# A change to a kernel

A Trainium2 kernel in raw Bass. Each change is traced through the code before it is run; then its result is given, and at the end why.

## The inputs

From the reference program:

~~~python
D_MODEL = 1024
BATCH = 1
SEQ = 256
DEPTH = 4
CTX_LEN = 256
GRID_W = 64
N_MIXERS = 3
EPS = 1e-6
NA_HEADS = 16
NA_HEAD_DIM = D_MODEL // NA_HEADS
NA_KH = 8
NA_KW = 16
NA_SCALE = NA_HEAD_DIM ** -0.5
RET_HEADS = 4
RET_QK_DIM = D_MODEL // RET_HEADS
RET_V_DIM = 2 * D_MODEL // RET_HEADS
RET_CHUNK = 128
ROPE_BASE = 10000.0
CONV_WIDTH = 31
FFN_HIDDEN = 2816
FFN_CONV_WIDTH = 3
N_NA_LAYERS = (DEPTH + 2) // 3
N_RET_LAYERS = (DEPTH + 1) // 3
N_CONV_LAYERS = DEPTH // 3
kernel_name = 'hybrid_na_retnet_conformer_dit'
F32 = jnp.float32
_drawn_inputs = setup_inputs
def setup_inputs(seed: int = 0) -> dict:
    key = jax.random.key(seed)
    ks = iter(jax.random.split(key, 48))
    D = D_MODEL
    def nrm(shape, scale):
        return jax.random.normal(next(ks), shape, F32) * scale
    base_logit = jnp.log(jnp.power(2.0, 5.0 + jnp.arange(RET_HEADS, dtype=F32)) - 1.0)
    return {
        'x': nrm((BATCH, SEQ, D), 1.0),
        'c': nrm((BATCH, D), 1.0),
        'ctx': nrm((BATCH, CTX_LEN, D), 1.0),
        'c_ctx': nrm((D,), 1.0),
        'ada_w': nrm((DEPTH, D, 6 * D), D ** -0.5),
        'ada_b': nrm((DEPTH, 6 * D), 0.02),
        'norm_mix': 1.0 + nrm((DEPTH, D), 0.1),
        'norm_ffn': 1.0 + nrm((DEPTH, D), 0.1),
        'na_w_qkv': nrm((N_NA_LAYERS, D, 3 * D), D ** -0.5),
        'na_w_o': nrm((N_NA_LAYERS, D, D), D ** -0.5),
        'na_q_gain': 1.0 + nrm((N_NA_LAYERS, NA_HEAD_DIM), 0.1),
        'na_k_gain': 1.0 + nrm((N_NA_LAYERS, NA_HEAD_DIM), 0.1),
        'na_rpb': nrm((N_NA_LAYERS, NA_HEADS, 2 * NA_KH - 1, 2 * NA_KW - 1), 0.1),
        'ret_w_q': nrm((N_RET_LAYERS, D, RET_HEADS * RET_QK_DIM), D ** -0.5),
        'ret_w_k': nrm((N_RET_LAYERS, D, RET_HEADS * RET_QK_DIM), D ** -0.5),
        'ret_w_v': nrm((N_RET_LAYERS, D, RET_HEADS * RET_V_DIM), D ** -0.5),
        'ret_w_g': nrm((N_RET_LAYERS, D, RET_HEADS * RET_V_DIM), D ** -0.5),
        'ret_w_o': nrm((N_RET_LAYERS, RET_HEADS * RET_V_DIM, D), (RET_HEADS * RET_V_DIM) ** -0.5),
        'ret_gn_gain': 1.0 + nrm((N_RET_LAYERS, RET_HEADS * RET_V_DIM), 0.1),
        'ret_decay_logit': base_logit + nrm((N_RET_LAYERS, 2, RET_HEADS), 0.1),
        'cv_w_pw1': nrm((N_CONV_LAYERS, D, 2 * D), D ** -0.5),
        'cv_b_pw1': nrm((N_CONV_LAYERS, 2 * D), 0.02),
        'cv_w_dw': nrm((N_CONV_LAYERS, CONV_WIDTH, D), CONV_WIDTH ** -0.5),
        'cv_b_dw': nrm((N_CONV_LAYERS, D), 0.02),
        'cv_ln_g': 1.0 + nrm((N_CONV_LAYERS, D), 0.1),
        'cv_ln_b': nrm((N_CONV_LAYERS, D), 0.02),
        'cv_w_pw2': nrm((N_CONV_LAYERS, D, D), D ** -0.5),
        'cv_b_pw2': nrm((N_CONV_LAYERS, D), 0.02),
        'ffn_w_up': nrm((DEPTH, D, 2 * FFN_HIDDEN), D ** -0.5),
        'ffn_w_dw': nrm((DEPTH, FFN_CONV_WIDTH, FFN_HIDDEN), FFN_CONV_WIDTH ** -0.5),
        'ffn_b_dw': nrm((DEPTH, FFN_HIDDEN), 0.02),
        'ffn_w_down': nrm((DEPTH, FFN_HIDDEN, D), FFN_HIDDEN ** -0.5),
    }
def setup_inputs(seed=0):
    import zlib
    import numpy as np
    out = dict(_drawn_inputs(seed))
    spreads = {}
    factors = {'na_q_gain': 4.091,
     'na_k_gain': 4.361,
     'na_rpb': 8.0,
     'cv_b_pw1': 8.0,
     'cv_b_dw': 8.0,
     'cv_ln_b': 8.0,
     'cv_b_pw2': 6.909,
     'ffn_b_dw': 3.375}
    for name, (base, spread) in spreads.items():
        noise = np.random.default_rng([zlib.crc32(name.encode()), seed]).standard_normal(out[name].shape)
        drawn = base * np.exp(spread * noise) if base else spread * noise
        out[name] = __import__('jax').numpy.asarray(drawn.astype(out[name].dtype))
    for name, factor in factors.items():
        out[name] = (out[name] * factor).astype(out[name].dtype)
    return out
~~~

## The kernel

This version passes the check below. Parts that the changes do not touch are left out, as marked.

~~~python
from contextlib import ExitStack
import numpy as np
import concourse.bass as bass
from concourse import mybir
F32 = mybir.dt.float32
F32R = mybir.dt.float32r
ALU = mybir.AluOpType
ACT = mybir.ActivationFunctionType
AX = mybir.AxisListType.X
P = 128
D = 1024
C = D // P
CTX = 256
SEQ = 256
T = CTX + SEQ
TB = T // P
DEPTH = 4
GRID_W = 64
EPS = 1e-6
ALL = slice(0, T)
CT = slice(0, CTX)
XT = slice(CTX, T)
NA_HEADS = 16
# ... lines 24 to 29 left out
RET_HEADS = 4
RET_QK = D // RET_HEADS
# ... lines 32 to 42 left out
GROUP = 8 * P
# ... lines 44 to 50 left out
class Step:
    def __init__(self, first, per=0, i=0):
        self.first, self.per, self.i = first, per, i
        self.slot = first % SLOTS
        self.n = first + per * i
        self.lap = first // SLOTS + (per // SLOTS) * i
    def ahead(self, k):
        return Step(self.first + k, self.per, self.i)
# ... lines 59 to 94 left out
        self.last = layer == DEPTH - 1
# ... lines 96 to 98 left out
        self.u0 = 8 * C if self.last else 0
        self.wide0 = 4 * C if self.last else 0
        per = 2 * len(self.blocks)
        self.ends = {n: (n // per, 0 if n % 8 == 3 and not self.last else 1) for n in range(3, self.n, 4)}
# ... lines 103 to 112 left out
def bodies(engine, count, unroll=False):
    if unroll:
        yield from range(count)
    else:
        with engine.Fori(0, count) as i:
            yield i
def peeled(engine, count):
    yield 0, True
    if count > 1:
        with engine.Fori(1, count) as i:
            yield i, False
def build(nc, x, ada, weights, ada_in, ada_bias, gain, na_gain, rpb, na_mask, rope, decay, dist, gn_gain,
# ... lines 125 to 127 left out
    with ctx:
        def sb(name, shape, dt=F32):
            return ctx.enter_context(nc.sbuf_tensor(name, shape, dt))
        def sem(name):
            return ctx.enter_context(nc.semaphore(name))
        X = sb("X", [P, C, T])
        Hhi = sb("Hhi", [P, C, T], F32R)
        Hlo = sb("Hlo", [P, C, T], F32R)
# ... lines 136 to 139 left out
        hb = sb("hb", [P, 2, T])
        total = sb("total", [P, T])
        square = sb("square", [P, 2, T])
        root = sb("root", [P, T])
# ... lines 144 to 146 left out
        rows = sb("rows", [P, 512])
        mod = sb("mod", [P, 2, 6 * C, 2])
        scale = sb("scale", [P, 2, C, 2])
        cfull = sb("cfull", [P, C, 2])
        csilu = sb("csilu", [P, C, QUAD])
        bias_ada = sb("bias_ada", [P, DEPTH, 6 * C])
        gains = sb("gains", [P, DEPTH, 2, C])
        qk_gain = sb("qk_gain", [P, 2, 2])
        mask = sb("mask", [P, GRID_W])
        cos_sin = sb("cos_sin", [P, 2, SEQ])
        logit = sb("logit", [P, 2 * RET_HEADS])
        small = sb("small", [P, 3, 2 * RET_HEADS])
        log_gamma = sb("log_gamma", [P, 2 * RET_HEADS])
        gn = sb("gn", [P, RET_VC])
        cvb = sb("cvb", [P, 6, C])
        cvf = sb("cvf", [P, C, CONV_W])
        fff = sb("fff", [P, DEPTH, FC, 4])
        one = sb("one", [P, P])
        one_head = sb("one_head", [P, P])
        ident = sb("ident", [P, P])
# ... lines 167 to 174 stand in the diff
        def region(*tensors):
            with ExitStack() as stack:
                return [stack.enter_context(nc.sbuf_tensor(n, s, dt)) for n, s, dt in tensors]
        RING = 2 * FC * T
        cv = hb
        ada_raw, = region(("ada_raw", [P, 16, GROUP], F32))
        Ghi, Glo = region(("Ghi", [P, FC, T], F32R), ("Glo", [P, FC, T], F32R))
        _, ada_ring = region(("ring_skip", [P, RING], F32), ("ada_ring", [P, 4, GROUP], F32))
        QK, V, rel, wide_pT = region(
            ("QK", [P, 2 * C, T], F32), ("V", [P, TB, D], F32), ("rel", [P, NA_HEADS, 6, GRID_W], F32),
            ("wide_pT", [P, 2, 2, TB, CTX], F32))
        _, narrow_pT = region(
            ("narrow_skip", [P, 2 * C * T + TB * D + NA_HEADS * 6 * GRID_W + 2 * TB * CTX], F32),
            ("narrow_pT", [P, 2, 2, CTX], F32))
        _, rel_in = region(("na_qk", [P, 2 * C * T], F32), ("rel_in", [P, NA_HEADS // 2 * 6, GRID_W], F32))
        _, na_sq, na_root = region(("na_skip", [P, 2 * C * T + TB * D + NA_HEADS * 6 * GRID_W], F32),
                                   ("na_sq", [P, 2, T], F32), ("na_root", [P, 4, T], F32))
        QKr, Vr, On, decay_t = region(
            ("QKr", [P, 2 * C, T], F32), ("Vr", [P, TB, 2 * D], F32), ("On", [P, TB, 2 * D], F32),
            ("decay_t", [P, 2, DIST_W], F32))
# ... lines 195 to 203 stand in the diff
            ("glu_s", [P, 2, T], F32), ("Dhi", [P, 2, PE_TAPS, P], F32R), ("Dlo", [P, 2, PE_TAPS, P], F32R),
            ("w_hi", [P, C, PE_TAPS], F32R), ("w_lo", [P, C, PE_TAPS], F32R), ("one_d", [P, P], F32))
        bank = [ctx.enter_context(nc.psum_tensor(f"bank{b}", [P, 512], F32)) for b in range(8)]
        first_ada = [sem(f"first_ada{s}") for s in range(16)]
        ada_loaded = [sem(f"ada_loaded{s}") for s in range(4)]
# ... lines 209 to 216 left out
        tile_free = sem("tile_free")
# ... lines 218 to 246 left out
        exped = sem("exped")
        p_turned = sem("p_turned")
# ... lines 249 to 251 left out
        inverted = sem("inverted")
        p_scaled = sem("p_scaled")
# ... lines 254 to 256 left out
        mask_made = sem("mask_made")
        ret_scored = sem("ret_scored")
        weighted = sem("weighted")
        ret_out = sem("ret_out")
# ... lines 261 to 294 left out
        FREE0 = 4
# ... lines 296 to 325 left out
        block = ctx.enter_context(nc.Block())
        @block.sync
        def _(sp):
# ... lines 329 to 376 left out
            sp.wait_ge(tile_free, FREE0 + last["down_tile"] + C)
# ... lines 378 to 380 left out
        def _(pool):
            g = nc.gpsimd
            def clear_total(r, tok):
                if r:
                    pool.wait_ge(norm_summed, upto(r - 1, XT))
                g.memset(total[:, tok], 0.0).then_inc(sum_step, 1)
            def add_square(r, nth, c, tok):
                g.tensor_tensor(square[:, c % 2, tok], X[:, c, tok], X[:, c, tok], ALU.mult).then_inc(sum_step, 1)
                pool.wait_ge(sum_step, sum_first(r) + 2 + 2 * nth)
                g.tensor_tensor(total[:, tok], total[:, tok], square[:, c % 2, tok], ALU.add).then_inc(sum_step, 1)
            def after_residual(r, tile0, tok):
                clear_total(r, tok)
                whole = C - 1 - (HALVED[r] == 2)
                for c in range(whole):
                    pool.wait_ge(tile_free, FREE0 + tile0 + 1 + c)
                    add_square(r, c, c, tok)
                if whole == C - 2:
                    pool.wait_ge(ctx_added, ctx_first(r) + 1)
                    add_square(r, whole, whole, CT)
                    pool.wait_ge(tile_free, FREE0 + tile0 + 1 + whole)
                    add_square(r, whole + 1, whole, XT)
            def pairs_staged(layer):
# ... lines 403 to 406 left out
                some = NA_HEADS // 2
                for half in range(2):
                    if half:
                        pool.wait_ge(rel_ready, 2 * j + 1)
                    for par in range(2):
                        for a in range(6):
                            at = (j * NA_HEADS + some * half) * RPB_H * RPB_W + (a + 5 - par) * RPB_W - 48
                            src = bass.AP(rpb.tensor, at, [[1, GRID_W], [RPB_H * RPB_W, some], [1, GRID_W]])
                            dst = rel_in[:, :, :].rearrange("p (h a) k -> p h a k", a=6)
                            g.dma_start(dst[64 * par:64 * par + 64, :, a, :], src).then_inc(rel_loaded, 16)
# ... lines 417 to 419 left out
                    g.tensor_tensor(rel[:, some * half:some * (half + 1), :, :].rearrange("p h a k -> p (h a) k"),
                                    rel_in[:, :, ::-1],
                                    mask[:, None, :].to_broadcast([P, some * 6, GRID_W]), ALU.add)\
                        .then_inc(rel_ready, 1)
                pool.wait_ge(rel_ready, 2 * j + 2)
# ... lines 425 to 433 stand in the diff
            clear_total(0, ALL)
            for c in range(C - 1):
                add_square(0, c, c, ALL)
            for layer, p in enumerate(layers):
                r = 2 * layer
                if layer % 3 == 0:
                    pairs_staged(layer)
                    out_tile = p["mix_tile"] + 24
                elif layer % 3 == 1:
                    def add(dst, a0, b0):
                        return g.tensor_tensor(dst, decay_t[:, 0, a0:a0 + CTX], decay_t[:, 1, b0:b0 + CTX], ALU.add)
                    for h in range(RET_HEADS):
                        if h:
                            pool.wait_ge(mask_made, 6 * h)
                        else:
                            pool.wait_ge(rope_step, 17)
                        g.dma_start(decay_t[:, :, :], dist).then_inc(dist_loaded, 16)
# ... lines 451 to 460 stand in the diff
                    for t in (U, Uhi, Ulo):
                        g.memset(t[:, :, :, 0:CONV_PAD].bitcast(F32), 0.0).then_inc(pads_cleared, 1)
                        g.memset(t[:, :, :, CTX + CONV_PAD:].bitcast(F32), 0.0).then_inc(pads_cleared, 1)
                    out_tile = p["mix_tile"] + 16
                after_residual(r + 1, out_tile, norm_tokens(layer, 1))
                if layer < DEPTH - 1:
                    after_residual(r + 2, p["down_tile"], ALL)
        @block.tensor
        def _(pe):
            t = nc.tensor
            def three(dst, st, w, hi, lo, start, stop):
                t.matmul(dst, Whi[:, st.slot, w], hi, start=start, stop=False)
                t.matmul(dst, Whi[:, st.slot, w], lo, start=False, stop=False)
                return t.matmul(dst, Wlo[:, st.slot, w], hi, start=False, stop=stop)
            def three_moving(dst, st, w, hi, lo, start, stop):
                t.matmul(dst, hi, Whi[:, st.slot, w], start=start, stop=False)
                t.matmul(dst, lo, Whi[:, st.slot, w], start=False, stop=False)
                return t.matmul(dst, hi, Wlo[:, st.slot, w], start=False, stop=stop)
            def tile(index, static, groups, hi, lo, tok, ready=None):
                pe.wait_ge(tile_free, index + 1)
                dst, k, count = bank[static % 4], 0, sum(n for _, n in groups)
                for st, n in groups:
                    pe.wait_ge(lo_split, st.n + 1)
                    for q in range(n):
                        if ready:
                            pe.wait_ge(ready[0], ready[1] + k + 1)
                        last = three(dst[:, tok], st, slice(P * q, P * q + P), hi[:, k, tok], lo[:, k, tok],
                                     k == 0, k == count - 1)
                        k += 1
                    last.then_inc(weights_used, 1)
            def two_tiles(index, steps, tok, ready):
                pe.wait_ge(tile_free, index + 2)
# ... lines 493 to 500 left out
            def three_tiles(index, steps, ready, r):
# ... lines 502 to 506 left out
                pe.wait_ge(tile_free, index + 2)
# ... lines 508 to 517 left out
                pe.wait_ge(tile_free, index + 3)
# ... lines 519 to 528 left out
            def last_halves(index, tiles, groups, hi, lo, r):
                for m in tiles:
                    pe.wait_ge(tile_free, index + m + 1)
# ... lines 532 to 567 left out
            def norm_sum(r, tok):
                pe.wait_ge(sum_step, sum_first(r + 1) - (2 if tok == CT and HALVED[r] == 2 else 0))
# ... lines 570 to 582 left out
            def tokens_major(first, count, tile0):
                for i, peeled_off in peeled(pe, count // 2):
                    for y in range(2):
                        for b in range(TB):
                            if not peeled_off:
                                pe.wait_ge(tile_free, tile0 + b + 1 + TB * (y - 1) + 2 * TB * i)
                            elif V_BANKS[y][b] < 4:
                                pe.wait_ge(tile_free, tile0 + V_BANKS[y][b] + 1)
# ... lines 591 to 600 left out
            def na(layer, p):
# ... lines 602 to 613 left out
                            three_tiles(p["mix_tile"], steps[:3], p["mix_ready"], 2 * layer)
# ... lines 615 to 617 left out
                                tile(p["mix_tile"] + k, m, [(steps[m], C)], Hhi, Hlo, tok)
# ... lines 619 to 627 left out
                tokens_major(p["v"], 2, p["mix_tile"] + 16)
                h = Heads(layer)
                def scores(n):
                    i, par, b = h.units[n]
                    keys = CT if b < 2 else ALL
                    half = slice(64 * par, 64 * par + 64)
                    if n >= 4:
                        pe.wait_ge(exped, h.u0 + n - 3)
                    t.matmul(bank[n % 4][:, keys], QK[half, i, P * b:P * b + P], QK[half, 8 + i, keys],
# ... lines 637 to 639 left out
                        pe.wait_ge(narrow_copied, h.narrow(n))
                    else:
                        pe.wait_ge(wide_copied, h.wide(n))
                def turn(n):
                    i, par, b = h.units[n]
                    pe.wait_ge(p_scaled, h.u0 + n + 1)
# ... lines 646 to 653 stand in the diff
                    copies(n - 1)
                    copies(n)
                    if h.group(n) >= 2:
                        pe.wait_ge(h_ready, p["o_ready"] + h.group(n) - 1)
                    turned = wide_pT[:, h.parity(i), :, :, :] if stream else narrow_pT
                    n_keys = TB if stream else 2
                    for kb in range(n_keys):
                        for par in range(2):
                            last = t.matmul(bank[h.out_bank(i, stream)][64 * par:64 * par + 64, 0:CTX],
                                            V[:, kb, NA_HD * (2 * i + par):NA_HD * (2 * i + par + 1)],
                                            turned[:, par, kb, :], start=kb == 0, stop=kb == n_keys - 1)
                    last.then_inc(attended, 1)
                for s in range(h.n // 2 + 3):
                    if s == 0:
                        pe.wait_ge(tile_free, FREE0 + p["mix_tile"] + 2 * C + TB)
                    if s == 1:
                        pe.wait_ge(tile_free, FREE0 + p["mix_tile"] + 2 * C + 2 * TB)
# ... lines 671 to 676 left out
                    if 2 * s - 5 in h.ends:
                        attend(2 * s - 5)
                tok = XT if last_layer else ALL
                pe.wait_ge(h_ready, p["o_ready"] + (C if last_layer else 2 * C))
                groups = [[(Step(p["o"] + m), C)] for m in range(C)]
                for m in range(C if last_layer else C - 2):
                    tile(p["mix_tile"] + 24 + m, m, groups[m], Hhi, Hlo, tok)
# ... lines 684 to 687 left out
                if not last_layer:
                    pe.wait_ge(mod_ready, 10)
                    last_halves(p["mix_tile"] + 28, (2, 3), groups[4:], Hhi, Hlo, 1)
            def retention(p):
                for i, first in peeled(pe, 4):
                    if first:
                        three_tiles(p["mix_tile"], [Step(p["mix"] + m) for m in range(3)], p["mix_ready"], 2)
# ... lines 695 to 719 stand in the diff
                            last.then_inc(ret_out, 1)
                scores(0)
# ... lines 722 to 730 stand in the diff
                        pe.wait_ge(ot_copied, c - 3)
                    for b in range(TB):
# ... lines 733 to 739 stand in the diff
                for m in range(C - 1):
                    tile(p["mix_tile"] + 48 + m, m, groups[m], Yhi, Ylo, ALL)
                last_halves(p["mix_tile"] + 52, (3,), groups[4:], Yhi, Ylo, 3)
            def conv(p):
                def gated(c):
                    steps = [Step(p["mix"] + 2 * c + m) for m in range(2)]
                    if c == 0:
                        three_tiles(p["mix_tile"], steps + [steps[1].ahead(1)], p["mix_ready"], 4)
                    else:
                        for m in range(1 if c == 1 else 0, 2):
                            tile(p["mix_tile"] + 2 * c + m, 2 * c + m, [(steps[m], C)], Hhi, Hlo, ALL)
                def taps_of(c):
# ... lines 752 to 756 left out
                    for n, tap in enumerate(pe_taps):
                        window = slice(tap, tap + CTX)
                        hi, lo = Uhi[:, k, :, window], Ulo[:, k, :, window]
                        dst = bank[6 + k][:, :].rearrange("p (s n) -> p s n", s=2)
# ... lines 761 to 788 left out
                        two_tiles(p["mix_tile"] + 16, [Step(p["o"] + m) for m in range(2)], ALL, p["o_ready"])
                    for m in range(2 if first else 0, 4 if first else 2):
                        tile(p["mix_tile"] + 16 + m + 4 * i, m, groups[m if first else 4 + m], Hhi, Hlo, ALL)
                last_halves(p["mix_tile"] + 20, (2, 3), groups[4:], Hhi, Hlo, 5)
# ... lines 793 to 850 left out
        def _(act):
# ... lines 852 to 855 left out
            def split(st):
                st = st.ahead(LEAD)
                if not isinstance(st.n, int) or st.n < n_groups:
                    split_group(st)
            def square_last(r, tok):
# ... lines 861 to 864 left out
                else:
                    act.wait_ge(tile_free, FREE0 + residual_end(r))
# ... lines 867 to 901 left out
            def na(layer, p):
# ... lines 903 to 921 left out
                for i in bodies(act, 2):
                    for quarter in range(4):
                        split(Step(p["v"] + quarter, 4, i))
                h = Heads(layer)
                a.preload_act_table(ACT.Exp)
                def copy_turned(n):
                    i, par, b = h.units[n]
                    act.wait_ge(p_turned, h.u0 + n + 1)
                    before = n // 4 - (4 if last_layer else 2)
                    if before >= 0:
                        act.wait_ge(attended, h.u0 // 4 + before + 1)
                    a.activation(wide_pT[:, h.parity(i), par, :, P * (b - 2):P * (b - 1)],
                                 bank[4 + n % 2][:, :].rearrange("p (k q) -> p k q", q=P), ACT.Copy)\
                        .then_inc(wide_copied, 1)
                def exponentials(n):
                    i, par, b = h.units[n]
                    keys = CT if b < 2 else ALL
                    act.wait_ge(peaked, h.u0 + n + 1)
# ... lines 940 to 957 stand in the diff
                a.preload_act_table(ACT.Sqrt)
                for m in range(C if last_layer else C - 2):
                    split(Step(p["o"] + m))
            def retention(p):
                act.wait_ge(lg_step, 2)
# ... lines 963 to 965 left out
                for i in bodies(act, 4):
                    for m in range(4):
                        split(Step(p["mix"] + m, 4, i))
                for i in bodies(act, 4):
                    for m in range(4):
                        split(Step(p["v"] + m, 4, i))
                act.wait_ge(lg_step, 6)
                def decays(h):
                    act.wait_ge(dist_loaded, 16 * (h + 1))
                    for way in range(2):
                        lg = log_gamma[:, RET_HEADS * way + h:RET_HEADS * way + h + 1]
                        a.activation(decay_t[:, way, :], decay_t[:, way, :], ACT.Exp, scale=lg).then_inc(decayed, 1)
                decays(0)
                for h in range(RET_HEADS):
                    if h + 1 < RET_HEADS:
                        decays(h + 1)
# ... lines 982 to 997 stand in the diff
                for m in range(2 * C - 2):
                    split(Step(p["o"] + m))
            def conv(p):
                def diagonals(c):
                    if c >= 2:
                        act.wait_ge(conv_done, c - 1)
                    for n in range(PE_TAPS):
                        a.activation(Dhi[:, c % 2, n, :], ident[:, :], ACT.Identity,
                                     scale=w_hi[:, c, n:n + 1].bitcast(F32))
                        last = a.activation(Dlo[:, c % 2, n, :], ident[:, :], ACT.Identity,
# ... lines 1008 to 1013 left out
                for c in range(C):
# ... lines 1015 to 1021 left out
                    act.wait_ge(tile_free, FREE0 + p["mix_tile"] + 2 * c + 1)
# ... lines 1023 to 1033 left out
                for c in range(C):
# ... lines 1035 to 1037 left out
                    a.activation(square[:, c % 2, :], Wc[:, c, :], ACT.Square).then_inc(ln_square, 1)
# ... lines 1039 to 1042 left out
                for c in range(C):
# ... lines 1044 to 1047 left out
                    a.activation(Hhi[:, c, :], hb[:, c % 2, :], ACT.Copy).then_inc(h_hi, 1)
# ... lines 1049 to 1051 left out
            def ffn(layer, p):
# ... lines 1053 to 1055 left out
                for i in bodies(act, FC // 2):
                    for m in range(4):
                        split(Step(p["up"] + m, 4, i))
                        k = m // 2
                        act.wait_ge(tile_free, FREE0 + p["up_tile"] + m + 1 + 4 * i)
# ... lines 1061 to 1091 left out
        def _(dve):
# ... lines 1093 to 1097 left out
            def split(st):
                st = st.ahead(LEAD)
                if not isinstance(st.n, int) or st.n < n_groups:
                    split_group(st)
            def ada_rows(index):
                dve.wait_ge(ada_used, index - ADA_FIRST + 1)
                v.tensor_copy(rows[:, :], bank[6][:, :]).then_inc(rows_copied, 1)
# ... lines 1105 to 1122 left out
            def norm_scale(r):
                layer, part = r // 2, r % 2
                dve.wait_ge(mod_ready, (10 if part else 4) if layer == 0 else ADA_SLICES * (layer + 1))
                v.scalar_tensor_tensor(scale[:, part, :, :],
                                       mod[:, layer % 2, C * (3 * part + 1):C * (3 * part + 2), :],
                                       1.0, gains[:, layer, part, :].unsqueeze(2).to_broadcast([P, C, 2]),
                                       ALU.add, ALU.mult).then_inc(scale_ready, 1)
                dve.wait_ge(scale_ready, r + 1)
            def normed_chunks(r, half, first, end):
# ... lines 1132 to 1135 left out
                def low(c):
                    dve.wait_ge(h_hi, ready + c + 1)
                    v.scalar_tensor_tensor(Hlo[:, c, hs], ring[c % 4][:, hs],
                                           mod[:, layer % 2, 3 * C * part + c, half:half + 1],
                                           Hhi[:, c, hs].bitcast(F32), ALU.add, ALU.subtract).then_inc(h_ready, 1)
                if first == 0:
                    dve.wait_ge(norm_rstd, upto(r, XT if half or r == 0 else CT))
                for c in range(first, end):
                    if c >= 4:
                        dve.wait_ge(h_ready, ready + c - 3)
                    v.scalar_tensor_tensor(ring[c % 4][:, hs], X[:, c, hs], scale[:, part, c, half:half + 1],
                                           spread_bank(r, hs)[:, hs], ALU.mult, ALU.mult).then_inc(norm_scaled, 1)
# ... lines 1148 to 1179 left out
            def add_half(layer, part):
                def add(m, src, half, hs, done):
                    v.scalar_tensor_tensor(X[:, m, hs], src[:, hs], mod[:, layer % 2, C * (3 * part + 2) + m, half:half + 1],
                                           X[:, m, hs], ALU.mult, ALU.add).then_inc(done, 1)
                return add
            def residual(layer, part, src, m, tok):
# ... lines 1186 to 1188 left out
                last.then_inc(tile_free, 1)
# ... lines 1190 to 1208 left out
            def tokens_major(first, count, dst):
                for i in bodies(dve, count // 2):
                    for y in range(2):
# ... lines 1212 to 1214 left out
                        for b in range(TB):
                            v.tensor_copy(dst[:, b, bass.ts(2 * i + y, 512)], bank[V_BANKS[y][b]][:, :])\
                                .then_inc(tile_free, 1)
            def na(layer, p):
# ... lines 1219 to 1221 left out
                for nth, tok in ((0, ALL), (1, XT if last_layer else ALL)):
                    part = 1 - nth
                    def normed(m, k, i, tok):
                        dve.wait_ge(qk_root, qk0 + k + 1)
                        v.reciprocal(na_root[:, m, tok], na_root[:, m, tok]).then_inc(qk_rstd, 1)
                        dve.wait_ge(qk_rstd, qk0 + k + 1)
                        v.scalar_tensor_tensor(QK[:, C * part + m + 4 * i, tok], bank[m][:, tok],
                                               qk_gain[:, j, part:part + 1],
                                               na_root[:, m, tok], ALU.mult, ALU.mult).then_inc(tile_free, 1)
# ... lines 1231 to 1244 left out
                def peaks(n):
                    i, par, b = h.units[n]
                    keys = CT if b < 2 else ALL
                    dve.wait_ge(scored, h.u0 + n + 1)
                    if b >= 2:
                        a0 = 2 if b == 2 else 0
                        sx = bank[n % 4][:, XT].rearrange("p (r k) -> p r k", k=GRID_W)
                        v.tensor_tensor(sx, sx, rel[:, 2 * i + par, a0:a0 + 4, :], ALU.add).then_inc(biased, 1)
# ... lines 1253 to 1261 stand in the diff
                    if n >= 8:
                        dve.wait_ge(attended, n // 4 - 1)
                    v.tensor_copy(narrow_pT[:, par, :, P * b:P * b + P],
                                  bank[4 + n % 2][:, CT].rearrange("p (k q) -> p k q", q=P)).then_inc(narrow_copied, 1)
                def out_low(n):
                    i, stream = h.ends[n]
                    hs = XT if stream else CT
                    dve.wait_ge(h_hi, p["o_ready"] + n // 4 + 1)
                    v.tensor_tensor(Hlo[:, i, hs], bank[h.out_bank(i, stream)][:, 0:CTX], Hhi[:, i, hs].bitcast(F32),
                                    ALU.subtract).then_inc(h_ready, 1)
# ... lines 1272 to 1282 stand in the diff
                    if 2 * s - 7 in h.ends:
                        out_low(2 * s - 7)
                tok = XT if last_layer else ALL
                projected(layer, 0, p["o"], 1, tok, {} if layer else ADA_IN_O, 0)
            def retention(p):
                cos, sin = cos_sin[:, 0, :], cos_sin[:, 1, :]
                v.tensor_scalar(small[:, 1, :], logit[:, :], -1.0, None, ALU.mult).then_inc(lg_step, 1)
# ... lines 1290 to 1296 left out
                for i in bodies(dve, 4):
                    for k in range(2):
                        split(Step(p["mix"] + 2 * k, 4, i))
# ... lines 1300 to 1304 left out
                        v.tensor_tensor(rope_t[:, 0, :], first[:, XT], cos, ALU.mult)
                        v.tensor_tensor(rope_t[:, 1, :], first[:, XT], sin, ALU.mult)
                        v.tensor_copy(QKr[:, j, CT], first[:, CT]).then_inc(tile_free, 1)
                        v.tensor_tensor(rope_t[:, 2, :], second[:, XT], sin, ALU.mult)
                        v.tensor_tensor(rope_t[:, 3, :], second[:, XT], cos, ALU.mult)
                        v.tensor_copy(QKr[:, j + 1, CT], second[:, CT]).then_inc(tile_free, 1)
                        dve.wait_ge(tile_free, FREE0 + p["mix_tile"] + 2 * k + 2 + 4 * i)
                        v.tensor_tensor(QKr[:, j, XT], rope_t[:, 0, :], rope_t[:, 2, :], ALU.subtract)\
                            .then_inc(rope_step, 1)
                        v.tensor_tensor(QKr[:, j + 1, XT], rope_t[:, 1, :], rope_t[:, 3, :], ALU.add)\
                            .then_inc(rope_step, 1)
# ... lines 1316 to 1325 stand in the diff
                    if h + 1 < RET_HEADS:
                        weighted_scores(h + 1)
                    dve.wait_ge(ret_out, 3 * h + 3)
                    for b in range(TB):
                        v.bn_stats(stats[:, b, :], bank[4 + b][:, :]).then_inc(gn_stat, 1)
                    dve.wait_ge(gn_stat, 2 * TB * h + TB)
                    for b in range(TB):
                        v.bn_aggr(mv[:, b, :], stats[:, b, :]).then_inc(gn_stat, 1)
                    dve.wait_ge(gn_root, h + 1)
                    v.reciprocal(sd4[:, :], sd4[:, :]).then_inc(gn_rstd, 1)
                    dve.wait_ge(gn_rstd, h + 1)
# ... lines 1337 to 1349 stand in the diff
                projected(1, 0, p["o"], 2, ALL, {}, 0)
            def conv(p):
                w4 = Wc[:, :, :].rearrange("p c (s n) -> p c s n", s=2)
                z4 = odd[:, :, :].rearrange("p k (s n) -> p k s n", s=2)
                inside = slice(CONV_PAD, CONV_PAD + CTX)
                def add_pe_taps(c):
                    dve.wait_ge(conv_done, c + 1)
                    dve.wait_ge(tap_done, (len(taps) + 1) * (c + 1))
                    v.scalar_tensor_tensor(Wc[:, c, :], bank[6 + c % 2][:, :], cvb[:, 2, c:c + 1], odd[:, c % 2, :],
                                           ALU.add, ALU.add).then_inc(taps_summed, 1)
                v.tensor_scalar(one_d[:, :], one[:, :], 1.0 / D, None, ALU.mult)
# ... lines 1361 to 1364 left out
                for c in range(C):
# ... lines 1366 to 1369 left out
                    v.scalar_tensor_tensor(U[:, k, :, inside], bank[2 * k][:, :].rearrange("p (s n) -> p s n", s=2),
                                           cvb[:, 0, c:c + 1], pair, ALU.add, ALU.mult).then_inc(tile_free, 1)
                    if c == 0:
                        split(steps[0])
                    dve.wait_ge(tile_free, FREE0 + p["mix_tile"] + 2 * c + 1)
                    dve.sem_inc(tile_free, 1)
                    done = (len(taps) + 1) * c
                    for n, tap in enumerate(taps):
                        w = cvf[:, c, tap:tap + 1]
                        acc = w4[:, c, :, :] if n % 2 == 0 else z4[:, k, :, :]
                        if n < 2:
                            v.tensor_scalar(acc, U[:, k, :, tap:tap + CTX], w, None, ALU.mult).then_inc(tap_done, 1)
                        else:
# ... lines 1383 to 1385 left out
                            v.scalar_tensor_tensor(acc[:, :, lo:hi], U[:, k, :, lo + tap:hi + tap], w, acc[:, :, lo:hi],
                                                   ALU.mult, ALU.add).then_inc(tap_done, 1)
# ... lines 1388 to 1396 left out
                    v.tensor_tensor(odd[:, k, :], odd[:, k, :], Wc[:, c, :], ALU.add).then_inc(tap_done, 1)
# ... lines 1398 to 1402 left out
                v.reciprocal(token_root[:, :], token_root[:, :]).then_inc(ln_rstd, 1)
# ... lines 1404 to 1413 left out
                for c in range(C):
                    if c >= 2:
                        dve.wait_ge(h_ready, p["o_ready"] + c - 1)
                    v.tensor_tensor(hb[:, c % 2, :], Wc[:, c, :], bank[4][:, :], ALU.mult).then_inc(ln_scaled, 1)
# ... lines 1418 to 1420 left out
                def biased_out(c, src, tok):
                    dve.wait_ge(tile_free, FREE0 + p["mix_tile"] + 16 + c - 1)
# ... lines 1423 to 1431 left out
                def add(c, src, half, hs, done):
                    if half == 0:
                        dve.wait_ge(tile_free, FREE0 + p["mix_tile"] + 16 + c - 1)
                    v.tensor_scalar(glu_s[:, c % 2, hs], src[:, hs], cvb[:, 5, c:c + 1], None, ALU.add)\
                        .then_inc(cv_y, 1)
                    dve.wait_ge(cv_y, c + 2 * half + 1)
                    add_half(2, 0)(c, glu_s[:, c % 2, :], half, hs, done)
                norm_halves(5, (C - 2, C - 1), add, [Step(p["o"] + C - 2 + n) for n in range(2)])
            def ffn(layer, p):
# ... lines 1441 to 1443 left out
                for i in bodies(dve, FC // 2):
                    for m in range(4):
# ... lines 1446 to 1452 left out
                        if m % 2 == 0:
# ... lines 1454 to 1457 left out
                            v.tensor_scalar(c3, u3, f[:, 0, 1:2], f[:, 0, 3:4], ALU.mult, ALU.add).then_inc(ffn_tap, 1)
                            dve.wait_ge(ffn_tap, 2 * FC * layer + 2 * k + 1 + 4 * i)
                            v.scalar_tensor_tensor(c3[:, :, 1:], u3[:, :, :-1], f[:, 0, 0:1], c3[:, :, 1:],
                                                   ALU.mult, ALU.add).then_inc(ffn_tap, 1)
                            dve.wait_ge(ffn_tap, 2 * FC * layer + 2 * k + 2 + 4 * i)
                            v.scalar_tensor_tensor(c3[:, :, :-1], u3[:, :, 1:], f[:, 0, 2:3], c3[:, :, :-1],
                                                   ALU.mult, ALU.add).then_inc(tile_free, 1)
                            split(st)
                        else:
                            dve.wait_ge(gelu_done, FC * layer + k + 1 + 2 * i)
                            v.tensor_tensor(cv[:, k, tok], cv[:, k, tok], bank[m][:, tok], ALU.mult)\
                                .then_inc(tile_free, 1)
# ... lines 1470 to 1476 left out
            dve.sem_inc(tile_free, FREE0)
# ... lines 1478 to 1480 left out
            for s in range(4):
                dve.wait_ge(ada_rows_made, s + 1)
                v.tensor_copy(rows[:, :], bank[5 + s % 2][:, :]).then_inc(rows_copied, 1)
# ... lines 1484 to 1588 left out
~~~

## The check

Each version is built for the chip and then run in the instruction-level simulator with its race detector on. The run must end, and the outputs must be finite and agree with the reference within bounds. A version can fail by a data race, a semaphore race, a deadlock, NaN or inf, wrong values, a read of memory that it has not written, or a refusal by the build. The simulator fills memory that was never written with NaN and refuses most reads of bytes that still belong to an earlier tile.

## Change 1, to the kernel above

~~~diff
--- before.py
+++ after.py
@@ -167,8 +167,8 @@
         picker = sb("picker", [P, 2])
         eps = sb("eps", [P, 1])
         peak = sb("peak", [P, 4])
-        psum_p = sb("psum_p", [P, 4])
-        rinv = sb("rinv", [P, 4])
+        psum_p = sb("psum_p", [P, 4, 2])
+        rinv = sb("rinv", [P, 4, 2])
         stats = sb("stats", [P, TB, 6])
         mv = sb("mv", [P, TB, 2])
         sd4 = sb("sd4", [P, TB])
@@ -195,9 +195,10 @@
         OT, = region(("OT", [P, RET_VC, T], F32))
         Yhi, Ylo = region(("Yhi", [P, RET_VC, T], F32R), ("Ylo", [P, RET_VC, T], F32R))
         _, rope_t = region(("ret_skip", [P, 2 * C * T + 2 * TB * 2 * D], F32), ("rope_t", [P, 4, SEQ], F32))
-        A = [hb[:, 0, :], square[:, 0, :], square[:, 1, :]]
+        A = [[hb[:, 0, :], square[:, 0, :], square[:, 1, :]], [hb[:, 1, :], root[:, :], total[:, :]]]
         ring = [hb[:, 0, :], hb[:, 1, :], square[:, 0, :], square[:, 1, :]]
         prob = ring
+        inverse = rows[:, :].rearrange("p (u q) -> p u q", q=P)
         U, Uhi, Ulo, odd, Wc, glu_s, Dhi, Dlo, w_hi, w_lo, one_d = region(
             ("U", [P, 2, 2, CTX + 2 * CONV_PAD], F32), ("Uhi", [P, 2, 2, CTX + 2 * CONV_PAD], F32R),
             ("Ulo", [P, 2, 2, CTX + 2 * CONV_PAD], F32R), ("odd", [P, 2, T], F32), ("Wc", [P, C, T], F32),
@@ -425,9 +426,16 @@
                 h = Heads(layer)
                 for n, (i, par, b) in enumerate(h.units):
                     keys = CT if b < 2 else ALL
-                    pool.wait_ge(inverted, h.u0 + n + 1)
-                    g.tensor_scalar(prob[n % 4][:, keys], prob[n % 4][:, keys], rinv[:, n % 4:n % 4 + 1], None,
-                                    ALU.mult).then_inc(p_scaled, 1)
+                    pool.wait_ge(inverted, h.u0 // 2 + n // 2 + 1)
+                    over_sum = rinv[:, n // 2 % 4, par:par + 1]
+                    if b < 2:
+                        g.tensor_scalar(prob[n % 4][:, keys], prob[n % 4][:, keys], over_sum, None, ALU.mult)\
+                            .then_inc(p_scaled, 1)
+                    else:
+                        if n >= 4:
+                            pool.wait_ge(p_turned, h.u0 + n - 3)
+                        g.tensor_scalar(inverse[:, n % 4, :], ident[:, :], over_sum, None, ALU.mult)\
+                            .then_inc(p_scaled, 1)
             g.memset(csilu[:, :, :], 0.0).then_inc(c_ready, 1)
             g.memset(eps[:, :], EPS).then_inc(c_ready, 1)
             pool.wait_ge(x_loaded, 16)
@@ -451,10 +459,11 @@
                         pool.wait_ge(decayed, 2 * h + 2)
                         for b, (left, right) in enumerate((((P, 3 * P), (3 * P, P)), ((0, 2 * P), (2 * P, 0)),
                                                            ((P, 3 * P), (0, 2 * P)))):
-                            if h:
-                                pool.wait_ge(ret_out, 3 * (h - 1) + b + 1)
-                            add(A[b][:, CT], *left).then_inc(mask_made, 1)
-                            add(A[b][:, XT], *right).then_inc(mask_made, 1)
+                            if h >= 2:
+                                pool.wait_ge(ret_out, 3 * (h - 2) + b + 1)
+                            add(A[h % 2][b][:, CT], *left).then_inc(mask_made, 1)
+                            add(A[h % 2][b][:, XT], *right).then_inc(mask_made, 1)
+                    pool.wait_ge(ret_out, 3 * RET_HEADS)
                     out_tile = p["mix_tile"] + 48
                 else:
                     pool.wait_ge(norm_summed, upto(r, XT))
@@ -646,8 +655,11 @@
                     if n >= 2:
                         copies(n - 2)
                     for kb in range(2 if b < 2 else TB):
-                        last = t.transpose(bank[4 + n % 2][:, P * kb:P * kb + P], prob[n % 4][:, P * kb:P * kb + P],
-                                           ident[:, :])
+                        dst, block = bank[4 + n % 2][:, P * kb:P * kb + P], prob[n % 4][:, P * kb:P * kb + P]
+                        if b < 2:
+                            last = t.transpose(dst, block, ident[:, :])
+                        else:
+                            last = t.matmul(dst, block, inverse[:, n % 4, :], start=True, stop=True)
                     last.then_inc(p_turned, 1)
                 def attend(n):
                     i, stream = h.ends[n]
@@ -695,25 +707,29 @@
                     for m in range(3 if first else 0, 4):
                         tile(p["mix_tile"] + m + 4 * i, m, [(Step(p["mix"] + m, 4, i), C)], Hhi, Hlo, ALL)
                 tokens_major(p["v"], 4, p["mix_tile"] + 16)
-                pe.wait_ge(tile_free, FREE0 + p["mix_tile"] + 32)
                 pe.wait_ge(rope_step, 17)
                 def scores(h):
-                    if h:
-                        pe.wait_ge(weighted, 3 * h)
                     for kb in range(TB):
+                        if h and kb < 3:
+                            pe.wait_ge(weighted, 3 * (h - 1) + kb + 1)
+                        elif h == 0 and kb in (0, 2):
+                            pe.wait_ge(tile_free, FREE0 + p["mix_tile"] + (28 if kb == 0 else 29))
                         dst = bank[kb][:, :] if kb < 2 else bank[2][:, CTX * (kb - 2):CTX * (kb - 1)]
                         for d in range(2):
                             last = t.matmul(dst, QKr[:, C + 2 * h + d, P * kb:P * kb + P],
                                             QKr[:, 2 * h + d, ALL if kb < 2 else XT], start=d == 0, stop=d == 1)
-                    last.then_inc(ret_scored, 1)
+                        if kb != 2:
+                            last.then_inc(ret_scored, 1)
                 def mix_values(h):
                     for kb in range(TB):
                         pe.wait_ge(weighted, 3 * h + min(kb, 2) + 1)
                         for b in range(0 if kb < 2 else 2, TB):
                             if h and kb == 0:
                                 pe.wait_ge(gn_done, TB * (h - 1) + b + 1)
-                            a = A[kb][:, P * b:P * b + P] if kb < 2 else \
-                                A[2][:, CTX * (kb - 2) + P * (b - 2):CTX * (kb - 2) + P * (b - 1)]
+                            if h == 0 and kb == 0 and b == 0:
+                                pe.wait_ge(tile_free, FREE0 + p["mix_tile"] + 32)
+                            a = A[h % 2][kb][:, P * b:P * b + P] if kb < 2 else \
+                                A[h % 2][2][:, CTX * (kb - 2) + P * (b - 2):CTX * (kb - 2) + P * (b - 1)]
                             last = t.matmul(bank[4 + b][:, :], a, Vr[:, kb, RET_V * h:RET_V * (h + 1)],
                                             start=kb == 0, stop=kb == (1 if b < 2 else 3))
                         if kb != 2:
@@ -722,9 +738,12 @@
                 for h in range(RET_HEADS):
                     if h + 1 < RET_HEADS:
                         scores(h + 1)
+                    else:
+                        pe.wait_ge(weighted, 3 * RET_HEADS)
+                        for m in range(2):
+                            tile(p["mix_tile"] + 32 + m, m, [(Step(p["g"] + m), C)], Hhi, Hlo, ALL)
                     mix_values(h)
-                for m in range(2):
-                    tile(p["mix_tile"] + 32 + m, m, [(Step(p["g"] + m), C)], Hhi, Hlo, ALL)
+                tile(p["mix_tile"] + 34, 2, [(Step(p["g"] + 2), C)], Hhi, Hlo, ALL)
                 pe.wait_ge(gn_done, TB * RET_HEADS)
                 for c in range(RET_VC):
                     if c >= 4:
@@ -733,7 +752,7 @@
                         last = t.transpose(bank[4 + c % 4][:, P * b:P * b + P], On[:, b, P * c:P * c + P], ident[:, :])
                     last.then_inc(gn_turned, 1)
                 for i, first in peeled(pe, 4):
-                    for m in range(2 if first else 0, 4):
+                    for m in range(3 if first else 0, 4):
                         tile(p["mix_tile"] + 32 + m + 4 * i, m, [(Step(p["g"] + m, 4, i), C)], Hhi, Hlo, ALL)
                 pe.wait_ge(tile_free, FREE0 + p["mix_tile"] + 48)
                 groups = [[(Step(p["o"] + 2 * m), 8), (Step(p["o"] + 2 * m + 1), 8)] for m in range(C)]
@@ -940,18 +959,18 @@
                     if n >= 4:
                         act.wait_ge(p_turned, h.u0 + n - 3)
                     a.activation(prob[n % 4][:, keys], bank[n % 4][:, keys], ACT.Exp, bias=peak[:, n % 4:n % 4 + 1],
-                                 accum_out=psum_p[:, n % 4:n % 4 + 1]).then_inc(exped, 1)
+                                 accum_out=psum_p[:, n // 2 % 4, par:par + 1]).then_inc(exped, 1)
                 def out_high(n):
                     i, stream = h.ends[n]
                     act.wait_ge(attended, h.u0 // 4 + n // 4 + 1)
                     a.activation(Hhi[:, i, XT if stream else CT], bank[h.out_bank(i, stream)][:, 0:CTX], ACT.Copy)\
                         .then_inc(h_hi, 1)
                 for s in range(h.n // 2 + 4):
-                    if 2 * s - 7 in h.ends:
-                        out_high(2 * s - 7)
                     for n in (2 * s, 2 * s + 1):
                         if n < h.n:
                             exponentials(n)
+                    if 2 * s - 7 in h.ends:
+                        out_high(2 * s - 7)
                     for n in (2 * s - 4, 2 * s - 3):
                         if 0 <= n < h.n and h.units[n][2] >= 2:
                             copy_turned(n)
@@ -982,16 +1001,19 @@
                     a.preload_act_table(ACT.Sqrt)
                     act.wait_ge(gn_stat, 2 * TB * (h + 1))
                     a.activation(sd4[:, :], mv[:, :, 1], ACT.Sqrt, bias=eps[:, :]).then_inc(gn_root, 1)
+                    if h == 2:
+                        split(Step(p["g"]))
                 for c in range(RET_VC):
                     act.wait_ge(gn_turned, c + 1)
                     a.activation(OT[:, c, :], bank[4 + c % 4][:, :], ACT.Copy).then_inc(ot_copied, 1)
                 a.preload_act_table(ACT.Silu)
-                for i in bodies(act, 4):
+                for i, first in peeled(act, 4):
                     for m in range(4):
                         st = Step(p["g"] + m, 4, i)
                         act.wait_ge(weights_used, st.n + 1)
                         a.activation(ring[m], bank[m][:, :], ACT.Silu).then_inc(gate_silu, 1)
-                        split(st)
+                        if not (first and m == 0):
+                            split(st)
                         act.wait_ge(y_made, m + 1 + 4 * i)
                         a.activation(Yhi[:, m + 4 * i, :], ring[m], ACT.Copy).then_inc(y_hi, 1)
                 a.preload_act_table(ACT.Sqrt)
@@ -1253,9 +1275,11 @@
                         dve.wait_ge(biased, h.wide(n))
                     v.tensor_reduce(peak[:, n % 4:n % 4 + 1], bank[n % 4][:, keys], axis=AX, op=ALU.max,
                                     negate=True).then_inc(peaked, 1)
-                def invert_sum(n):
-                    dve.wait_ge(exped, h.u0 + n + 1)
-                    v.reciprocal(rinv[:, n % 4:n % 4 + 1], psum_p[:, n % 4:n % 4 + 1]).then_inc(inverted, 1)
+                def invert_sums(s):
+                    dve.wait_ge(exped, h.u0 + 2 * s + 2)
+                    if s >= 4:
+                        dve.wait_ge(p_scaled, h.u0 + 2 * s - 6)
+                    v.reciprocal(rinv[:, s % 4, :], psum_p[:, s % 4, :]).then_inc(inverted, 1)
                 def copy_turned(n):
                     i, par, b = h.units[n]
                     dve.wait_ge(p_turned, h.u0 + n + 1)
@@ -1272,11 +1296,10 @@
                 for s in range(h.n // 2 + 4):
                     if 2 * s < h.n:
                         peaks(2 * s)
-                    for n in (2 * s - 2, 2 * s - 1):
-                        if 0 <= n < h.n:
-                            invert_sum(n)
                     if 2 * s < h.n:
                         peaks(2 * s + 1)
+                    if 0 < s <= h.n // 2:
+                        invert_sums(s - 1)
                     for n in (2 * s - 4, 2 * s - 3):
                         if 0 <= n < h.n and h.units[n][2] < 2:
                             copy_turned(n)
@@ -1316,10 +1339,10 @@
                         split(st)
                 tokens_major(p["v"], 4, Vr)
                 def weighted_scores(h):
-                    dve.wait_ge(ret_scored, h + 1)
                     for b in range(3):
+                        dve.wait_ge(ret_scored, 3 * h + b + 1)
                         dve.wait_ge(mask_made, 6 * h + 2 * b + 2)
-                        v.scalar_tensor_tensor(A[b], bank[b][:, :], RET_QK ** -0.5, A[b],
+                        v.scalar_tensor_tensor(A[h % 2][b], bank[b][:, :], RET_QK ** -0.5, A[h % 2][b],
                                                ALU.mult, ALU.mult).then_inc(weighted, 1)
                 weighted_scores(0)
                 for h in range(RET_HEADS):
@@ -1337,13 +1360,16 @@
                     for b in range(TB):
                         v.tensor_scalar(On[:, b, RET_V * h:RET_V * (h + 1)], bank[4 + b][:, :], mv[:, b, 0:1],
                                         sd4[:, b:b + 1], ALU.subtract, ALU.mult).then_inc(gn_done, 1)
-                for i in bodies(dve, 4):
+                    if h == 2:
+                        split(Step(p["g"]))
+                for i, first in peeled(dve, 4):
                     for m in range(4):
                         dve.wait_ge(gate_silu, m + 1 + 4 * i)
                         v.scalar_tensor_tensor(ring[m], OT[:, m + 4 * i, :], gn[:, bass.ds(m + 4 * i, 1)],
                                                ring[m], ALU.mult, ALU.mult).then_inc(y_made, 1)
                         dve.wait_ge(y_made, m + 1 + 4 * i)
-                        split(Step(p["g"] + m, 4, i))
+                        if not (first and m == 0):
+                            split(Step(p["g"] + m, 4, i))
                         dve.wait_ge(y_hi, m + 1 + 4 * i)
                         v.tensor_tensor(Ylo[:, m + 4 * i, :], ring[m], Yhi[:, m + 4 * i, :].bitcast(F32),
                                         ALU.subtract).then_inc(tile_free, 1)
~~~

### Trace

**Step 1. The hunks in order.**
- Hunk 1: `psum_p` and `rinv` grow to [P,4,2].
- Hunk 2: `A` becomes two sets: hb0/sq0/sq1 and hb1/root/total. `inverse` becomes a view of `rows`, 4×128.
- Hunk 3 (Pool attention): waits on `inverted` count pairs. Wide units write ident·rinv into `inverse` instead of scaling `prob`.
- Hunk 4 (Pool masks): the `ret_out` wait moves two heads back, and a wait for 12 is added.
- Hunk 5 (PE `turn`): a wide unit uses a matmul against `inverse`.
- Hunk 6 (PE retention): `scores` waits per bank, `ret_scored` is incremented three times a head, and g tiles 0 and 1 run before `mix_values(3)`, g tile 2 after it.
- Hunk 7: the peeled g loop starts at m=3.
- Hunks 8 and 9 (ACT): the accumulator slot changes, `out_high` moves later, split(g) moves to h==2.
- Hunks 10 to 12 (DVE): `invert_sums` works by pair after both `peaks`, `weighted_scores` waits per bank, split(g) moves.

**Step 2. Arithmetic of the wide turn.** `matmul(dst, block, inverse[:, n % 4, :])` gives block.T @ inverse. `block` is prob[q,k] and `inverse` is diag(1/sum_q), so dst[k,q] = prob[q,k]/sum_q. That equals the transpose of the scaled block. All operands are fp32, the output is a 128-column slice of one bank, and each kb has start and stop. The Trainium skill's PSUM page says `first_mm` clears bits and not data, so four finished slices survive in one bank. Pool touches only SBUF here (`ident`, `rinv`, `inverse`).

**Step 3. Slots and counts, layer 0 (u0=0).** Pair s covers units 2s and 2s+1. ACT writes `psum_p[:, n // 2 % 4, par]`. This needs each pair to hold par 0 and par 1. `Heads.units` is left out, so the order cannot be confirmed; the printed lines do not contradict par as the fastest index.
- `invert_sums(0)` waits exped 2 and increments `inverted` to 1. Pool n=0,1 wait 0//2+1=1. n=5 waits 3, which is pair 2.
- s=4 writes rinv slot 0 again and waits `p_scaled` 2: units 0 and 1 are scaled. s=31 waits 56, units up to 55, and slot 3's last user is pair 27 (54, 55). Exact.
- psum_p slot: ACT n=8 waits p_turned 5, so unit 4 is turned, so pair 2 was inverted, and pair 0 was read before that.
- Layer 3: u0=64. Layer 0 gave 32 `inverted` increments, and n=0 waits 64//2+1=33. Matches.

**Step 4. Reuse of `inverse` and `prob`.** Pool n=4 waits p_turned 1; n=8 waits 5, so unit 4, the last reader of slot 0, is turned. Layer 3 with n<4 has no p_turned wait. It waits `inverted`, which follows exped, peaked and `scored`, and the PE issued `scored` after every earlier read of `rows`. Matmuls complete in program order per the Trainium skill's TensorE page, so those reads are over. `prob` for a wide unit is read by PE after p_scaled, which follows inverted and exped; ACT refills after p_turned n-3.

**Step 5. Does `rows` hold live ada data during attention?** DVE writes it in `ada_rows` from bank 6. Attention output goes to `out_bank`, and the printed ada work sits in `projected(... ADA_IN_O ...)`, after the head loop. There `dve.wait_ge(ada_used, ...)` comes from PE work after the last turn, so the next copy follows the last read of `inverse`. The sites inside the qk phase are left out. No printed line keeps a row copy open across the heads.

**Step 6. Can the new DVE order deadlock?** DVE now needs scores(2s+1) before invert pair s-1. If PE ran turn(2s-2) between the two scores, a cycle would arise. Those six PE lines are left out. With both scores first, scores(2s+1) needs exped 2s-2, met by step s-1 of ACT. exp(2s+1) needs unit 2s-3 turned, which needs pair s-2 inverted, done in DVE step s-1. That closes for this order. `out_high(2s-7)` now follows exp(2s+1). At s=9 it serves unit 11. PE's `attend` for unit 19 is at s=12 and waits for group 2 only, unit 11. No ring.

**Step 7. Masks.** Pool h=0 fills A[0], h=1 fills A[1] with no wait: hb1, root, total. Their norm use ended before rope_step 17, on which Pool waited; the squares of r=2 were summed by then. h=2, b=0 waits ret_out 1, b=2 waits 3. ret_out increments at kb 0, 1 and 3, and A[0][2] is read at kb 2 and 3, so 3 is right. h=3 waits 4..6. `total` is A[1][2], and `clear_total(3)` would clear it; `pool.wait_ge(ret_out, 3 * RET_HEADS)` stands before it. The later `add_square` also waits for output tiles.

**Step 8. Scores.** h=1, kb=0 waits weighted 1, kb=1 waits 2, kb=2 waits 3; kb=3 shares bank 2. DVE head h bank b waits ret_scored 3h+b+1; increments come at kb 0, 1, 3, so bank 2 is read after both halves. For h=0, PE waits 28 and then 29 copies instead of 32. 12 value copies mean y=0 of the last trip is drained. Bank 2 needs V_BANKS[1][0]==2 or bank 2 in the first set. `V_BANKS` is left out; the attention code likewise opens banks 0 and 1 after y=0, which fits. Reads of Vr and writes to banks 4 to 7 wait for 32 at `h == 0 and kb == 0 and b == 0`, before the first matmul.

**Step 9. Early g tiles.** At h=3 PE waits weighted 12, given by DVE at the start of its h=2 trip, before its ret_out 9 wait; no cycle. Banks 0 and 1 are then read out. Tile 34 goes to bank 2, also covered by 12. Banks 0 to 2 are not written again before ACT's Silu.
Does tile g+2 have its weights? Formerly g and g+1 ran without a gate split, so LEAD is at least 2. Split(g) at h==2 produces g+LEAD. Should its slot need weights_used g+1, PE gives this in tile 32, before mix_values(3), and that tile needs only the h=2 outputs up to weighted 12. DVE finishes gn_done(2) before split(g), so mix_values(3) is not starved. ACT and DVE both skip m=0 of the first trip, so each group is split once; trips 1 to 3 remain in Fori(1,4).

**Step 10. gn and the tail.** The first transposes into banks 4 to 7 wait gn_done 16. The g loop resumes at m=3, tile 35; tiles 32, 33, 34 are done once each. gate_silu and y_made counts start from 0 as before.

**Step 11. Weighing.** Every count that can be formed agrees. The riskiest new access is Pool's mask into `total` and its later clear, closed by the ret_out 12 wait; next is `inverse` in `rows`, closed by p_turned n-3. What remains rests on hidden orders: `units`, `V_BANKS` and the PE loop. The forecast is a pass.

Verdict before the run: it passes the check (chance of passing: 82 in 100).

### Result

The version passed the check. It also gave the right result on a Trainium2 chip.

## Why change 1 passed

A near version read memory that it had not written, or went out of bounds:

~~~text
RuntimeError: Attempt to read data for sbuf tensor ada_ring (id: 49) accessed memory that's potentially conflicting with
  - inverse (line 177, 
~~~

From that version to this one:

~~~diff
--- before.py
+++ after.py
@@ -187,7 +187,4 @@
             ("narrow_skip", [P, 2 * C * T + TB * D + NA_HEADS * 6 * GRID_W + 2 * TB * CTX], F32),
             ("narrow_pT", [P, 2, 2, CTX], F32))
-        _, inverse = region(
-            ("inverse_skip", [P, 2 * C * T + TB * D + NA_HEADS * 6 * GRID_W + 4 * TB * CTX], F32),
-            ("inverse", [P, 4, P], F32))
         _, rel_in = region(("na_qk", [P, 2 * C * T], F32), ("rel_in", [P, NA_HEADS // 2 * 6, GRID_W], F32))
         _, na_sq, na_root = region(("na_skip", [P, 2 * C * T + TB * D + NA_HEADS * 6 * GRID_W], F32),
@@ -202,4 +199,5 @@
         ring = [hb[:, 0, :], hb[:, 1, :], square[:, 0, :], square[:, 1, :]]
         prob = ring
+        inverse = rows[:, :].rearrange("p (u q) -> p u q", q=P)
         U, Uhi, Ulo, odd, Wc, glu_s, Dhi, Dlo, w_hi, w_lo, one_d = region(
             ("U", [P, 2, 2, CTX + 2 * CONV_PAD], F32), ("Uhi", [P, 2, 2, CTX + 2 * CONV_PAD], F32R),
~~~

The new access that could most easily have broken is Pool's write of the diagonal, `g.tensor_scalar(inverse[:, n % 4, :], ident[:, :], over_sum, ...)`. It needs 512 floats per partition that nothing else uses during attention.

The near version took them from a `region` overlay after a skip of `2 * C * T + TB * D + NA_HEADS * 6 * GRID_W + 4 * TB * CTX`, which is 8192 + 4096 + 6144 + 4096 = 22528 floats. `ada_ring` starts after `RING = 2 * FC * T`. With FC = 2816 / 128 = 22 (inferred, the line is left out) that is also 22528. So `inverse` covered the first 512 of the 1024 floats of `ada_ring` slot 0. The message names exactly these two, at a read of `ada_ring`; which instruction read it is not printed, likely one of the ada steps.

This version has `inverse = rows[:, :].rearrange("p (u q) -> p u q", q=P)`. `rows` is its own `sb` tensor of 512 floats, exactly 4 × 128, outside every overlay. Within attention, `pool.wait_ge(p_turned, h.u0 + n - 3)` guards a refilled slot. The printed ada copies into `rows` run before the layers or in `projected`, after the head loop. The rule about conflicting bytes comes from the check and the message, the offsets from the code.

The trace in hindsight. The forecast was right. Step 1 miscounts the hunks: the diff has 14, the PE retention change spans hunks 6 and 7, the peeled g loop is hunk 8, ACT has 9 and 10, and DVE has 11 to 14. Step 5 decided the place, but it rested on left-out qk lines and never compared the overlays with `ada_ring`.
Step 4, "n=8 waits 5": in layer 0 the printed `self.ends` makes units 0 to 3 of each eight narrow, so n=8 takes the `b < 2` branch without that wait; slot 0's next wide unit, n=12, waits 9. In layer 3 every unit is wide, and n=8 waits 64 + 5 = 69, which is unit 4 of that layer.
Step 6, "met by step s-1 of ACT": exped 2s-2 ends with unit 2s-3, step s-2.
Step 7, "h=1 fills A[1] with no wait": it waits `mask_made` 6 and `decayed` 4; only a `ret_out` wait is absent.
Steps 3, 6, 8 and 9 leaned on hidden `units`, the PE loop, `V_BANKS` and `LEAD`; the pass supports those readings for this kernel.

To carry over. When a change places a new scratch buffer in overlaid memory, add up its start and end and compare them with every overlay live at the same time, prefetch rings included. When it borrows a named buffer instead, list that buffer's other writers and the waits on each side.
